# A change to a kernel

A Trainium2 kernel in raw Bass. Each change is traced through the code before it is run; then its result is given, and at the end why.

## The inputs

From the reference program:

~~~python
D_MODEL = 2048
BATCH = 1
SEQ = 512
DEPTH = 1
DEC_BATCH = 8
DEC_SEQ = 1
PAST_LEN = 2048
PAGE_SIZE = 128
D_POOL = D_MODEL // 2
POOL_WINDOWS = (2, 4, 8, 16)
N_POOL_GROUPS = len(POOL_WINDOWS)
POOL_GROUP = D_POOL // N_POOL_GROUPS
POOL_MAX = max(POOL_WINDOWS)
D_ATTN = D_MODEL - D_POOL
HEAD_DIM = 64
N_HEADS = D_ATTN // HEAD_DIM
DILATED_PATTERNS = ((128, 1), (512, 4), (2048, 16))
WIN_MAX = max(w for w, _ in DILATED_PATTERNS)
BAND_BLOCK = 128
D_IN = 2 * D_POOL + 4 * D_ATTN
RMS_EPS = 1e-6
kernel_name = 'hybrid_pool_dilated_swa_step'
_drawn_inputs = setup_inputs
def setup_inputs(seed: int = 0) -> dict:
    key = jax.random.key(seed)
    ks = jax.random.split(key, 12)
    l_win = min(WIN_MAX, PAST_LEN)
    f32 = jnp.float32
    return {
        'x_prompt': jax.random.normal(ks[0], (BATCH, SEQ, D_MODEL), f32),
        'x_sample': jax.random.normal(ks[1], (DEC_BATCH, DEC_SEQ, D_MODEL), f32),
        'state_pool': jax.random.normal(ks[2], (DEPTH, DEC_BATCH, POOL_MAX - 1, D_POOL), f32),
        'cache_k_win': jax.random.normal(ks[3], (DEPTH, DEC_BATCH, l_win, N_HEADS, HEAD_DIM), f32),
        'cache_v_win': jax.random.normal(ks[4], (DEPTH, DEC_BATCH, l_win, N_HEADS, HEAD_DIM), f32),
        'norm_g': 1.0 + 0.05 * jax.random.normal(ks[5], (DEPTH, D_MODEL), f32),
        'w_in': jax.random.normal(ks[6], (DEPTH, D_MODEL, D_IN), f32) * D_MODEL ** -0.5,
        'pool_w': jax.random.normal(ks[7], (DEPTH, N_POOL_GROUPS, POOL_GROUP, POOL_GROUP), f32) * POOL_GROUP ** -0.5,
        'pool_scale': 1.0 + 0.1 * jax.random.normal(ks[8], (DEPTH, D_POOL), f32),
        'w_out': jax.random.normal(ks[9], (DEPTH, D_POOL + D_ATTN, D_MODEL), f32) * (D_POOL + D_ATTN) ** -0.5,
        'final_norm_g': 1.0 + 0.05 * jax.random.normal(ks[10], (D_MODEL,), f32),
    }
def setup_inputs(seed=0):
    import zlib
    import numpy as np
    out = dict(_drawn_inputs(seed))
    spreads = {}
    factors = {}
    for name, (base, spread) in spreads.items():
        noise = np.random.default_rng([zlib.crc32(name.encode()), seed]).standard_normal(out[name].shape)
        drawn = base * np.exp(spread * noise) if base else spread * noise
        out[name] = __import__('jax').numpy.asarray(drawn.astype(out[name].dtype))
    for name, factor in factors.items():
        out[name] = (out[name] * factor).astype(out[name].dtype)
    return out
~~~

## The kernel

This version passes the check below. Parts that the changes do not touch are left out, as marked.

~~~python
from contextlib import ExitStack
import concourse.bass as bass
import numpy as np
from concourse import mybir
from concourse.alu_op_type import AluOpType as ALU
F32 = mybir.dt.float32
F32R = mybir.dt.float32r
ACT = mybir.ActivationFunctionType
AX_X = mybir.AxisListType.X
P = 128
D_MODEL = 2048
SEQ = 512
NB = 8
NT = SEQ + NB
HT = NT // 2
D_HALF = 1024
HEADS, E = 16, 64
PAIRS = HEADS // 2
# ... lines 19 to 22 left out
KT = D_MODEL // P
CHUNKS = ((0, 6), (6, 11), (11, 16))
CK = 6
SLOTS = 3
NCH = 18
COL_OF = (2048, 3072, 4096, 0, 1024, 5120)
# ... lines 29 to 34 stand in the diff
POS = sum(POS_T) + 1
POS_AT = ((0, 8), (8, 14), (14, POS))
LW = 16 + SEQ + 16 * NB
ARENA = 15760
# ... lines 39 to 42 left out
SPLIT_ORDER = (0, 1, 2, 11, 12, 15)
RELOADED = (0, 1, 2)
STAGED = (8, 9, 10, 3, 11, 12, 4, 5, 13, 14)
# ... lines 46 to 48 left out
LAST = D_MODEL - 2 * P
TAIL_CHUNKS = ((0, 6), (6, 12), (12, 16))
HP = 2 * P
HN = NT - HP
# ... lines 53 to 95 left out
def layer_step(nc, x_prompt, x_sample, state_pool, cache_k, cache_v, norm_g, w_in, pool_w,
               pool_scale, w_out, final_g, consts, y_prompt, y_sample, pool_state_p, k_win_p,
               v_win_p, pool_state_s, k_new, v_new):
    with ExitStack() as ctx:
# ... lines 100 to 103 left out
        def sem(name):
            return ctx.enter_context(nc.semaphore(name))
# ... lines 106 to 110 left out
        def cache_rows(c):
            rows = c.rearrange("l b r h e -> (l b) r (h e)")
            def every(lo, hi, step):
                return rows[:, lo:hi, :].rearrange("b (r s) x -> s b r x", s=step)[0]
# ... lines 115 to 119 left out
        k_sq_out = k_win_p.rearrange("l b (c p) h e -> (l b p) c (h e)", p=SQ)
        kn_out = k_new.rearrange("l b s h e -> (l b s) (h e)")
        vn_out = v_new.rearrange("l b s h e -> (l b s) (h e)")
        psp_out = pool_state_p.rearrange("l b s c -> (l b s) c")
        pss_out = pool_state_s.rearrange("l b s c -> (l b) s c")
        pss_in = state_pool.rearrange("l b s c -> (l b) s c")
        yp = y_prompt.rearrange("b (t p) d -> (b p) t d", p=P)
# ... lines 127 to 132 stand in the diff
        w_hi = sb("w_hi", [P, SLOTS, CK, P], F32R)
        w_lo = sb("w_lo", [P, SLOTS, CK, P], F32R)
        q_hl = sb("q_hl", [P, SEQ], F32R)
        k_hh = sb("k_hh", [P, SEQ], F32R)
        k_ll = sb("k_ll", [P, SEQ], F32R)
        pt_hi = sb("pt_hi", [P, QT, SEQ], F32R)
        pt_lo = sb("pt_lo", [P, QT, SEQ], F32R)
        v_hl = sb("v_hl", [P, QT, 4 * E], F32R)
        pooled_hi = sb("pooled_hi", [P, 2, NT], F32R)
        pooled_lo = sb("pooled_lo", [P, 2, NT], F32R)
        stg_hi = sb("stg_hi", [P, NT], F32R)
        stg_lo = sb("stg_lo", [P, NT], F32R)
# ... lines 145 to 154 left out
        def carver():
            at = [0]
            def take(n):
                at[0] += n
                assert at[0] <= ARENA, at[0]
                return arena[:, at[0] - n:at[0]]
            return take
        take = carver()
# ... lines 163 to 170 left out
        take = carver()
# ... lines 172 to 186 left out
        row_sq = [take(SQ) for _ in range(3)]
# ... lines 188 to 192 left out
        part_st, part_t = take(2 * SQ), take(2 * SQ)
        away, share, share_sq = take(SQ), take(SQ), take(SQ)
        own_share = take(2 * NB)
        t16 = take(16)
        u_sq, k_sq = take(2 * SQ), take(SEQ)
        mix_in = [kk[:, NT * i:NT * i + NT] for i in range(5)] + [z_q]
        take = carver()
        take(POS * P + NT)
# ... lines 201 to 210 stand in the diff
            return {11: z_gp[0], 12: z_gp[1], 15: attn}[i]
        def pooled_at(pr):
            return lev[2 - pr // 2 % 2][:, 16:16 + NT]
        def after_split(i):
            return SPLIT_ORDER.index(i) + 1
        ss, ms, sd, rstd = stat[:, 0:5], stat[:, 5:10], stat[:, 10:15], stat[:, 15:20]
        nmax, den, rden = stat[:, 20:24], stat[:, 24:28], stat[:, 28:32]
        least, den_s = part_st[:, 0:2], part_st[:, SQ:SQ + 2]
# ... lines 219 to 221 left out
        ps_t = bank("ps_t")
        ps_o = bank("ps_o")
        ps_m = bank("ps_m")
        x_banks = (pj[1][0], pj[1][1], ps_s, ps_t)
# ... lines 226 to 245 left out
        w_used = sem("w_used")
# ... lines 247 to 275 left out
        pool_mixed = sem("pool_mixed")
# ... lines 277 to 286 left out
        attn_gated, mixed = sem("attn_gated"), sem("mixed")
        pmix_st = sem("pmix_st")
        stg_hi_done, stg_split, stg_st = sem("stg_hi_done"), sem("stg_split"), sem("stg_st")
        mov_in = {i: sem(f"mov_in{i}") for i, k in enumerate(OUT_K) if k in STAGED}
        kn_st, vn_st, us_st, up_st = sem("kn_st"), sem("vn_st"), sem("us_st"), sem("up_st")
# ... lines 292 to 298 stand in the diff
        half_added, half_sq = sem("half_added"), sem("half_sq")
        half_sq_v = sem("half_sq_v")
        f_sum, f_ms, f_sd, f_rs, f_st = (
            sem("f_sum"), sem("f_ms"), sem("f_sd"), sem("f_rs"), sem("f_st"))
        f_out, f_out_a, f_out_s = sem("f_out"), sem("f_out_a"), sem("f_out_s")
        IN_TILES = 6 * PAIRS
        IN_CHUNKS = NCH * PAIRS
        OUT_CHUNKS = 3 * KT
        def due(step):
            pr, j = divmod(step, NCH)
            if pr > PAIRS:
                return ()
            late = ((pr - 1, j + NCH, PLANS[pr - 1]),) if pr > 0 else ()
            return late + (((pr, j, PLANS[pr]),) if pr < PAIRS else ())
        def chunk_of(n):
            if n < IN_CHUNKS:
# ... lines 315 to 340 left out
        def out_bank(d):
            return (ps_s, ps_o) if d == 2 else pj[d % 2 if d < 2 else (d + 1) % 2]
        def last_chunk(d):
            return IN_CHUNKS + OUT_N[d, 2]
# ... lines 345 to 351 left out
        def _(sp):
            def load_chunk(n):
                t, c = chunk_of(n)
                lo, hi = span_of(n)
                dst = w_raw[:, n % SLOTS, 0:hi - lo, :]
                if n >= SLOTS:
                    sp.wait_ge(w_lo_done, n - 2)
                if n < IN_CHUNKS:
                    at = COL_OF[t] + P * (n // NCH)
                    sp.dma_start(dst, wi[:, lo:hi, at:at + P]).then_inc(raw_in[n % SLOTS], 16)
                    return
                cols = slice(P * t, P * t + P)
                if n >= TAIL and c > 0:
                    for at, k, m in (((0, 8, 5), (5, 6, 1)), ((0, 7, 1), (1, 13, 3)))[c - 1]:
                        sp.dma_start(dst[:, at:at + m, :],
                                     wo[:, k:k + m, cols]).then_inc(raw_in[n % SLOTS], 16)
                elif c == 2:
                    sp.dma_start(dst[:, 0:2, :], wo[:, 6:8, cols]).then_inc(raw_in[n % SLOTS], 16)
                    sp.dma_start(dst[:, 2:5, :], wo[:, 13:16, cols]).then_inc(raw_in[n % SLOTS], 16)
                else:
                    at = OUT_K[lo]
                    sp.dma_start(dst, wo[:, at:at + hi - lo, cols]).then_inc(raw_in[n % SLOTS], 16)
# ... lines 374 to 376 left out
            for c in range(XP):
                cols = slice(x_cols[c], x_cols[c + 1])
                sp.dma_start(x_nat[:, :, cols], xp[:, :, cols]).then_inc(x_in[c], 16)
                if c % 2 == 0:
                    load_chunk(c // 2)
            def load_past(dst, rows, pr, t, done):
                lo = POS_AT[t][0]
                to = dst[:, P * lo:P * (lo + POS_T[t])].rearrange("p (s x) -> p s x", x=P)
                sp.dma_start(to, rows[t][:, :, P * pr:P * pr + P]).then_inc(done, 16)
            def spread_rows(pr, i):
                new_pos = slice(P * (POS - 1), P * POS)
                to = (q_rep, kk[:, new_pos], vv[:, new_pos])[i]
# ... lines 389 to 393 left out
                for a in range(SQS):
                    sp.dma_start(to[:, SQ * a:SQ * a + SQ],
                                 row_sq[i][SQ * a:SQ * a + NB, :].unsqueeze(1).to_broadcast(
                                     [NB, PARTS, SQ])).then_inc(row_in[i], 16)
# ... lines 398 to 405 left out
            def reload(i):
                k = OUT_K[i]
                r = RELOADED.index(i)
                if r == 0:
                    sp.wait_ge(pmix_st, 16 * len(RELOADED))
                    sp.wait_ge(kq_sum, 3 * PAIRS)
                sp.dma_start(mix_in[r], mix_dram[k]).then_inc(mix_back[r], 16)
            def load_split(i):
                k = OUT_K[i]
                c = 0 if i < 6 else (1 if i < 11 else 2)
                sp.wait_ge(stg_st, 32 * len(STAGED))
# ... lines 417 to 422 stand in the diff
                sp.dma_start(x_res[q][:, 0:SEQ].rearrange("p (t x) -> p t x", t=QT),
                             xp[:, :, cols]).then_inc(xr_in[q], 16)
                sp.dma_start(x_res[q][0:NB, SEQ:SEQ + P], xs[:, cols]).then_inc(xr_in[q], 16)
                sp.dma_start(x_res[q][:, SEQ + P:SEQ + 2 * P],
                             final_g[cols].partition_broadcast(P)).then_inc(xr_in[q], 16)
            for step in range(IN_CHUNKS + OUT_CHUNKS):
                if step + 3 < IN_CHUNKS + OUT_CHUNKS:
                    load_chunk(step + 3)
                for pr, j, p in due(step):
# ... lines 432 to 444 left out
                    if j == 14:
                        sp.wait_ge(v_nat_c, pr + 1)
                        sp.dma_start(v_out[:, :, P * pr:P * pr + P],
                                     v_nat.rearrange("p (t x) -> p t x", t=QT)).then_inc(kv_st, 16)
                    if j == p.kn + 3:
                        sp.wait_ge(k_turned, pr + 1)
                        for a in range(SQS):
                            at = P * pr + SQ * a
                            sp.dma_start(k_sq_out[:, :, at:at + SQ],
                                         k_sq[SQ * a:SQ * a + SQ, :].rearrange(
                                             "p (c x) -> p c x", x=SQ)).then_inc(kv_st, 16)
                n = step - IN_CHUNKS
                if n == -4:
                    for r in range(3):
                        reload(RELOADED[r])
                for i in {-1: (3, 4, 5), 0: (6, 7, 8), 1: (9, 10), 2: (13, 14)}.get(n, ()):
                    load_split(i)
                if n == 7:
                    sp.wait_ge(m_split, len(SPLIT_ORDER))
                    sp.wait_ge(kv_st, KV_ST * PAIRS)
                    for e in range(3):
# ... lines 466 to 476 stand in the diff
                sp.dma_start(yp[:, 2, lo:hi], y[:, 2, lo:hi]).then_inc(f_st, 16)
                sp.wait_ge(f_out_a, i + 1)
                if last:
# ... lines 480 to 483 left out
            sp.dma_start(ys_out, y_s[0:NB, :]).then_inc(f_st, 16)
# ... lines 485 to 491 left out
                    if i == 3:
                        sp.wait_ge(f_out, 5 + 3 * b + 3)
                    sp.dma_start(yp[:, b, lo:hi], y[:, b, lo:hi]).then_inc(f_st, 16)
# ... lines 495 to 501 stand in the diff
            def keep_busy(n):
                for _ in range(n):
                    pe.matmul(ps_s[:, 0:HT], mov_lo[:, KT - 1, 0:P], mov_lo[:, KT - 1, 0:HT],
# ... lines 505 to 509 left out
            pe.transpose(ps_m[:, 0:KT], g_rows[0:KT, :], ident[0:KT, 0:KT]).then_inc(g_turned, 1)
# ... lines 511 to 524 left out
            def chunk(n):
                t, c = chunk_of(n)
                if n < IN_CHUNKS:
                    dst = pj[t % 2]
                    if c == 0:
                        pe.wait_ge(tile_out, 6 * (n // NCH) + t + 1)
                else:
                    dst = out_bank(t)
                    if c == 0 and t < 2:
                        pe.wait_ge(tile_out, IN_TILES + t + 1)
                    elif c == 0 and t == 2:
                        pe.wait_ge(pool_mixed, PAIRS)
                        pe.wait_ge(o_done, 2 * PAIRS)
                    elif c == 0:
                        pe.wait_ge(yt_done, t - 1)
# ... lines 540 to 543 left out
                if n >= IN_CHUNKS and c == 2:
                    order = (13, 14, 11, 12, 15)
                for k in order:
# ... lines 547 to 550 left out
                    if n >= IN_CHUNKS and t < 3:
                        if k in mov_in:
                            pe.wait_ge(mov_in[k], 32)
                        else:
                            pe.wait_ge(m_split, after_split(k))
# ... lines 556 to 562 stand in the diff
                        for i in range(2, 6):
                            turn_x(i)
                    if n < 3 and 2 <= k < KT - 4:
                        turn_x(k + 4)
                    if n == 5 and k == 13:
                        pe.wait_ge(rs_done, 4)
                        for i in range(QT):
                            turn(ps_s[:, P * i:P * i + P], rstd[:, i:i + 1].to_broadcast([P, P]))
                        turn(ps_m[:, 0:NB], rstd[0:NB, QT:QT + 1].to_broadcast([NB, P]),
                             NB).then_inc(rs_turned, 1)
                mm.then_inc(w_used, 1)
            def half_chunk(d, c):
                n = IN_CHUNKS + OUT_N[d, c]
                if c == 0:
                    pe.wait_ge(yt_done, d - 1)
                pe.wait_ge(w_lo_done, n + 1)
                lo, hi = TAIL_CHUNKS[c]
                for k in range(lo, hi):
                    whi, wlo = (w[:, k - lo, :] for w in w_at(n))
                    for i, (w, m) in enumerate(((whi, mov_hi), (whi, mov_lo), (wlo, mov_hi))):
                        mm = pe.matmul(out_bank(d)[0][:, 0:HN], w, m[:, k, HP:NT],
                                       start=(k == 0 and i == 0), stop=(k == KT - 1 and i == 2))
                if c == 2:
                    mm.then_inc(half_done, 1)
            def row_chunk(b, c):
                lo, hi = TAIL_CHUNKS[c]
                for k in range(lo, hi):
                    whi, wlo = (w[:, k - lo, :] for w in w_both(c))
                    for i, (m, w) in enumerate(((mov_hi, whi), (mov_lo, whi), (mov_hi, wlo))):
                        mm = pe.matmul(out_bank(KT - 2 + b)[1][:, 0:HP],
                                       m[:, k, P * b:P * b + P], w,
                                       start=(k == 0 and i == 0), stop=(k == KT - 1 and i == 2))
                if c == 2:
                    mm.then_inc(half_done, 1)
            def turn(dst, src, n=P):
                return pe.transpose(dst, src, ident[0:n, 0:n])
            def score(pr, h, u):
                pe.wait_ge(qk_split, 2 * pr + h + 1)
                if u == 0 and h == 0 and pr >= 2 and pr % 2 == 0:
                    pe.wait_ge(pool_mixed, pr)
# ... lines 603 to 606 left out
                for i, at in UNITS[u]:
# ... lines 608 to 610 left out
                    mm = pe.matmul(ps_s[:, at:at + n], q_hl[:, P * i:P * i + P], k_ll[:, 0:n],
                                   start=False, stop=True)
                mm.then_inc(scores, 1)
            def turn_p(pr, h, u):
# ... lines 615 to 618 left out
                elif pr >= 2 and pr % 2 == 0:
                    pe.wait_ge(pool_mixed, pr)
# ... lines 621 to 625 left out
            def pv(pr, h):
# ... lines 627 to 631 left out
                if h == 0 and pr > 0:
                    pe.wait_ge(mixed, pr)
                for j in range(QT):
# ... lines 635 to 637 left out
                    mm = pe.matmul(ps_o[:, P * j:SEQ], v, pt_lo[:, j, P * j:SEQ], start=False,
                                   stop=(j == QT - 1))
                mm.then_inc(pv_done, 1)
            def pool_mix(g, dt):
# ... lines 642 to 645 left out
                if dt == 1:
                    pe.wait_ge(pool_mixed, 2 * g + 1)
                for ct in range(2):
                    whi = pw_hi[:, ct, P * dt:P * dt + P]
                    wlo = pw_lo[:, ct, P * dt:P * dt + P]
                    for i, (w, m) in enumerate(((whi, pooled_hi), (whi, pooled_lo),
                                                (wlo, pooled_hi))):
                        for h, dst in enumerate((ps_s, ps_t)):
                            mm = pe.matmul(dst[:, 0:HT], w, m[:, ct, HT * h:HT * h + HT],
                                           start=(ct == 0 and i == 0), stop=(ct == 1 and i == 2))
                mm.then_inc(tile_done, 1)
            def attention(pr, j, p):
# ... lines 658 to 668 left out
                if j == 10:
                    pe.wait_ge(tile_out, 6 * pr + 5)
                    if pr > 0:
                        pe.wait_ge(v_nat_c, pr)
                        pe.wait_ge(o_done, 2 * pr)
                        pe.wait_ge(mixed, pr)
                    pe.wait_ge(st_in, 16 * pr + 16)
                    n = NB * HIST
                    turn(ps_o[:, 0:n], st_nat[0:n, :], n).then_inc(st_t, 1)
                    for t in range(QT):
                        tr = turn(ps_m[:, P * t:P * t + P], z_v[:, P * t:P * t + P])
# ... lines 680 to 684 left out
                if j == p.av:
                    pe.wait_ge(own_done, pr + 1)
                    pe.wait_ge(av_done, pr + 1)
                    if pr < PAIRS - 1:
                        pe.wait_ge(o_done, 2 * pr + 2)
                    else:
# ... lines 691 to 706 stand in the diff
                        turn_x(k)
                    keep_busy(8)
                    pe.sem_inc(w_used, 1)
                if step < IN_CHUNKS + OUT_N[KT - 2, 0]:
# ... lines 711 to 732 stand in the diff
                    if b == 0 and c == 0:
                        turn_half(KT - 1)
        @block.scalar
        def _(act):
            def split_hi(n):
# ... lines 738 to 740 left out
                if n >= TAIL and c == 1:
                    act.wait_ge(w_used, TAIL)
                elif 3 <= n < TAIL:
                    act.wait_ge(w_used, n - 1)
                act.activation(w_at(n)[0][:, 0:hi - lo, :], w_raw[:, n % SLOTS, 0:hi - lo, :],
                               ACT.Copy).then_inc(w_hi_done, 1)
            def square_x(t):
# ... lines 748 to 750 left out
                act.activation(junk_l[t % 2], x_nat[:, t, :], ACT.Square,
                               accum_out=ss_x[:, t, 0:1]).then_inc(sq_a, 1)
# ... lines 753 to 756 left out
            act.activation(mov_hi[:, :, SEQ:NT], xg_smp.rearrange("p (k b) -> p k b", k=KT),
                           ACT.Copy).then_inc(x_hi_done, 1)
            for k in range(KT):
# ... lines 760 to 762 left out
                if k < 2:
                    own = slice(0, 2) if k == 0 else slice(2, CK)
                    act.wait_ge(raw_in[0], 16)
                    act.activation(w_hi[:, 0, own, :], w_raw[:, 0, own, :],
                                   ACT.Copy).then_inc(first_hi if k == 0 else w_hi_done, 1)
                if k in (5, 10):
                    split_hi(k // 5)
            def qk_hi(pr, h):
                own, other = own_other(h)
# ... lines 772 to 774 left out
                act.activation(q_hl[own, :], z_q[own, 0:SEQ], ACT.Copy).then_inc(qk_hi_done, 1)
                act.activation(k_hh[own, :], z_k[own, 0:SEQ], ACT.Copy).then_inc(qk_hi_done, 1)
                act.activation(k_hh[other, :], z_k[own, 0:SEQ], ACT.Copy).then_inc(qk_hi_done, 1)
            def exps(pr, h, u):
                for i, at in UNITS[u]:
# ... lines 780 to 782 left out
                    act.activation(pb_, pb_, ACT.Exp, scale=-1.0, bias=nmax[:, i:i + 1],
                                   accum_out=den[:, i:i + 1]).then_inc(exped, 1)
# ... lines 785 to 800 left out
            def side(pr, h):
                own, other = own_other(h)
# ... lines 803 to 842 left out
            def late(pr, j, p):
# ... lines 844 to 847 left out
                if pr % 2 == 1 and j - 2 in p.mix:
                    dt = p.mix.index(j - 2)
                    if pr - 1 + dt in STAGED:
                        act.wait_ge(pool_mixed, pr + dt)
# ... lines 852 to 875 left out
                if j == 2 and pr % 2 == 1:
                    act.wait_ge(pw_in, 16 * (pr // 2) + 16)
                    act.activation(pw_hi[:, :, :], pw_raw, ACT.Copy).then_inc(pw_hi_done, 1)
# ... lines 879 to 897 left out
            def branch_hi(i):
                if i in RELOADED:
                    r = RELOADED.index(i)
                    act.wait_ge(mix_back[r], 16)
                elif i == 15:
                    act.wait_ge(mixed, PAIRS)
                else:
                    act.wait_ge(pool_mixed, PAIRS - 12 + i)
# ... lines 906 to 921 stand in the diff
                    n = P if t < QT else NB
# ... lines 923 to 935 stand in the diff
                    act.activation(rstd_bc[:, SEQ:NT], ps_m[:, 0:NB], ACT.Copy).then_inc(rstd_in, 1)
                for pr, j, p in due(step):
                    early(pr, j, p)
                if 0 < step < IN_CHUNKS + OUT_CHUNKS - 2:
                    split_hi(step + 2)
                if step == 1:
                    act.wait_ge(g_turned, 2)
                    act.activation(x_smp[0:NB, :], x_smp[0:NB, :], ACT.Square,
                                   accum_out=ss_x[0:NB, QT, 0:1]).then_inc(sq_p, 1)
                    square_x(0)
                if step == 2:
                    square_x(1)
                if step == 3:
# ... lines 949 to 951 left out
                for pr, j, p in due(step):
                    late(pr, j, p)
                n = step - IN_CHUNKS
# ... lines 955 to 960 left out
                    for i in (11, 12):
                        branch_hi(i)
                if n == 4:
# ... lines 964 to 981 stand in the diff
            act.activation(sd[:, 2:5], ms[:, 2:5], ACT.Sqrt).then_inc(f_sd, 1)
            act.wait_ge(f_rs, 4)
            for lo, hi in zip(Y_AT, Y_AT[1:-1] + (LAST,)):
                act.activation(y[:, 3, lo:hi], y[:, 3, lo:hi], ACT.Copy,
                               scale=rstd[:, 3:4]).then_inc(f_out_a, 1)
            act.activation(y_s[0:NB, 0:LAST], y_s[0:NB, 0:LAST], ACT.Copy,
                           scale=rstd[0:NB, QT:QT + 1]).then_inc(f_out_a, 1)
            for b in range(2):
                act.wait_ge(half_added, 3 + 2 * b)
                act.wait_ge(half_sq, 1 + b)
                act.activation(sq_wide[:, 0:P], y[:, b, LAST:LAST + P], ACT.Square,
                               accum_out=ss_y[:, b, KT - 2:KT - 1]).then_inc(half_sq, 1)
# ... lines 994 to 1000 left out
        def _(pool):
            for c in range(XP):
                pool.wait_ge(x_in[c], 16)
                cols = slice(x_cols[c], x_cols[c + 1])
# ... lines 1005 to 1012 left out
            def send_k_row(pr):
                pool.wait_ge(row_in[1], 16 * SQS * (pr + 1))
                pool.dma_start(kn_out[:, P * pr:P * pr + P], kk[0:P:PARTS, new_pos]).then_inc(kn_st, 16)
            def send_v_row(pr):
                pool.wait_ge(row_in[2], 16 * SQS * (pr + 1))
                pool.dma_start(vn_out[:, P * pr:P * pr + P], vv[0:P:PARTS, new_pos]).then_inc(vn_st, 16)
            def send_split(k):
                pool.wait_ge(stg_split, STAGED.index(k) + 1)
                pool.dma_start(hi_dram[k], stg_hi[:, :].bitcast(F32)).then_inc(stg_st, 16)
                pool.dma_start(lo_dram[k], stg_lo[:, :].bitcast(F32)).then_inc(stg_st, 16)
            def send_u(pr):
                pool.wait_ge(u_turned, pr + 1)
                for a in range(SQS):
                    cols = slice(P * pr + SQ * a, P * pr + SQ * a + SQ)
                    lo, hi = SQ * a, SQ * a + SQ
                    pool.dma_start(pss_out[:, HIST - 1, cols],
                                   u_sq[lo:lo + NB, SQ:2 * SQ]).then_inc(us_st, 16)
                    pool.dma_start(psp_out[:, cols], u_sq[hi - HIST:hi, 0:SQ]).then_inc(up_st, 16)
            for pr in range(PAIRS):
                if pr > 0:
                    g = pr // 2 - 1
                    if pr % 2 == 0:
                        for dt in range(2):
# ... lines 1036 to 1038 left out
                            pool.wait_ge(pool_mixed, 2 * g + dt + 1)
                            pool.dma_start(mix_dram[2 * g + dt], z_gp[dt]).then_inc(pmix_st, 16)
# ... lines 1041 to 1046 left out
        def _(dve):
# ... lines 1048 to 1080 left out
            for k in range(KT):
# ... lines 1082 to 1086 left out
                if k < 2:
                    own = slice(0, 2) if k == 0 else slice(2, CK)
# ... lines 1089 to 1103 left out
            def qk_lo(pr, h):
                own, other = own_other(h)
# ... lines 1106 to 1123 left out
            def bias_unit(pr, h, u):
# ... lines 1125 to 1129 left out
                for i, at in UNITS[u]:
                    n = P * (i + 1)
                    dve.tensor_tensor_reduce(out=pbuf[r % 2][:, at:at + n],
                                             in0=ps_s[:, at:at + n], in1=nbias[:, SEQ - n:SEQ],
                                             scale=1.0, scalar=3e38, op0=ALU.add, op1=ALU.min,
                                             accum_out=nmax[:, i:i + 1]).then_inc(biased, 1)
# ... lines 1136 to 1148 left out
            def head_out(pr, h):
                own, other = own_other(h)
# ... lines 1151 to 1169 left out
            def sample_bias(pr):
                sbt = tab[:, C_SB:C_SB + POS * HEADS].rearrange("p (s h) -> p s h", h=HEADS)
                dve.wait_ge(kq_sum, 3 * pr + 3)
                for h in range(2):
                    o = dve.tensor_tensor_reduce(out=ns_s[:, h::2], in0=sc_s[:, h::2],
                                                 in1=sbt[:, :, 2 * pr + h], scale=1.0, scalar=3e38,
                                                 op0=ALU.add, op1=ALU.min,
                                                 accum_out=least[:, h:h + 1])
# ... lines 1178 to 1189 left out
            def add_positions(pr, i, to, n, other):
                out = av if to is None else vv[:, P * to:P * (to + n)]
                to = to or 0
# ... lines 1193 to 1252 left out
            def pick_heads(pr):
                dve.wait_ge(av_sum, pr + 1)
                dve.wait_ge(ga_gate, pr + 1)
                for h in range(2):
                    own = slice(E * h, E * h + E)
# ... lines 1258 to 1260 left out
            def level(pr, i):
                src = lev[0] if i == 0 else lev[1 + (i - 1) % 2]
                dst = lev[1 + i % 2]
# ... lines 1264 to 1352 left out
            def late(pr, j, p):
# ... lines 1354 to 1405 left out
                if j == p.ur:
                    dve.wait_ge(tile_out, 6 * pr + 6)
                    if pr > 0:
                        dve.wait_ge(us_st, 16 * SQS * pr)
                        dve.wait_ge(up_st, 16 * SQS * pr)
                    dve.transpose(u_sq[:, 0:SQ], lev[0][:, 16 + SEQ - SQ:16 + SEQ])
                    dve.transpose(u_sq[:, SQ:2 * SQ].rearrange("p (a b) -> p a b", b=NB),
                                  lev[0][:, 31 + SEQ:LW:16].unsqueeze(1).to_broadcast(
                                      [P, SQ // NB, NB])).then_inc(u_turned, 1)
# ... lines 1415 to 1447 left out
                                             op1=ALU.mult).then_inc(ga_gate, 1)
                if j == p.gate + 1:
                    dve.wait_ge(ga_gate, pr + 1)
# ... lines 1451 to 1470 stand in the diff
                dve.tensor_tensor(ys, ys, gf.unsqueeze(1).to_broadcast([P, QT, P]), ALU.mult)
                dve.tensor_tensor(yss, yss, gf[0:NB, :], ALU.mult).then_inc(y_scaled, 1)
            for step in range(IN_CHUNKS + OUT_CHUNKS):
                for pr, j, p in due(step):
                    early(pr, j, p)
# ... lines 1476 to 1482 stand in the diff
                    dve.tensor_reduce(ss_x[:, 3, 0:1], junk_p, AX_X, ALU.add).then_inc(ss_done, 1)
                if step == 3:
                    dve.wait_ge(sq_a, 3)
                    dve.wait_ge(ss_done, 1)
# ... lines 1487 to 1495 left out
                for pr, j, p in due(step):
                    late(pr, j, p)
                n = step - IN_CHUNKS
                if n == 3:
                    for i in (11, 12):
                        branch_lo(i)
                if n == 4:
                    branch_lo(15)
# ... lines 1504 to 1510 stand in the diff
                rows_from, smp_from = ((ps_t, ps_m), (ps_s, ps_o))[q]
                cols = slice(P * d, P * d + P)
                dve.wait_ge(half_turned, q + 1)
                dve.wait_ge(xr_in[d % 3], 48 * (d // 3) + 48)
                dve.tensor_tensor(
                    y[:, 2:4, cols], rows_from[:, 0:HP].rearrange("p (t x) -> p t x", t=2),
                    x_res[d % 3][:, HP:SEQ].rearrange("p (t x) -> p t x", t=2), ALU.add)
                dve.tensor_tensor(y_s[0:NB, cols], smp_from[0:NB, 0:P],
                                  x_res[d % 3][0:NB, SEQ:SEQ + P], ALU.add).then_inc(half_added, 1)
            def row_add(b, d):
                c = P * (d - (KT - 2))
                dve.wait_ge(half_done, 3 + b)
                dve.tensor_tensor(y[:, b, P * d:P * d + P], out_bank(KT - 2 + b)[1][:, c:c + P],
                                  x_res[d % 3][:, P * b:P * b + P],
                                  ALU.add).then_inc(half_added, 1)
            def half_square():
                dve.wait_ge(half_added, 2)
                src = y[:, 3, LAST:D_MODEL]
                dve.tensor_tensor_reduce(out=sq_wide_v, in0=src, in1=src, scale=1.0, scalar=0.0,
                                         op0=ALU.mult, op1=ALU.add,
                                         accum_out=ss_y[:, 3, KT - 2:KT - 1])
                src = y_s[0:NB, LAST:D_MODEL]
                dve.tensor_tensor_reduce(out=sq_smp_v, in0=src, in1=src, scale=1.0, scalar=0.0,
                                         op0=ALU.mult, op1=ALU.add,
                                         accum_out=ss_y[0:NB, QT, KT - 2:KT - 1]
                                         ).then_inc(half_sq_v, 1)
            def row_square(b):
                dve.wait_ge(half_added, 4 + 2 * b)
                dve.wait_ge(half_sq_v, 1 + b)
                src = y[:, b, LAST + P:D_MODEL]
                dve.tensor_tensor_reduce(out=sq_wide_v[:, 0:P], in0=src, in1=src, scale=1.0,
                                         scalar=0.0, op0=ALU.mult, op1=ALU.add,
                                         accum_out=ss_y[:, b, KT - 1:KT]).then_inc(half_sq_v, 1)
            def root(i, own):
# ... lines 1545 to 1547 left out
                dve.tensor_reduce(ss[:, own], ss_y[:, own, :], AX_X, ALU.add).then_inc(f_sum, 1)
# ... lines 1549 to 1593 left out
def kernel(**inputs):
# ... lines 1595 to 1598 left out
    for name in INS:
        a = np.ascontiguousarray(inputs[name])
        arrays[f"in_{name}"] = a
        args.append(nc.dram_tensor(f"in_{name}", a.shape, mybir.dt.from_np(a.dtype),
                                   kind="ExternalInput").ap())
# ... lines 1604 to 1610 left out
~~~

## The check

Each version is built for the chip and then run in the instruction-level simulator with its race detector on. The run must end, and the outputs must be finite and agree with the reference within bounds. A version can fail by a data race, a semaphore race, a deadlock, NaN or inf, wrong values, a read of memory that it has not written, or a refusal by the build. The simulator fills memory that was never written with NaN and refuses most reads of bytes that still belong to an earlier tile. The race detector takes semaphore waits and drains, with what follows from them, as order. Queue order serves between TensorE's matmuls and transposes, except in the row-tile case below; on another engine it does not order a compute instruction's write after an earlier compute instruction's read, whatever the distance. It also counts as data races, when nothing orders them, two engines on one PSUM bank and 32-partition quadrant, reads included; two matmuls from different row tiles of one tiling mode into one bank and quadrant; and two Pool instructions in which different Q7 cores both read or both write the same 16 partitions, the cores being counted from each operand's start partition. A wait on an engine's compute instruction covers its earlier compute instructions. Most reads of SBUF or PSUM bytes last written under another tensor's name are refused, padding included.

## Change 1, to the kernel above

~~~diff
--- before.py
+++ after.py
@@ -29,6 +29,7 @@
 QT = SEQ // P
 SQ = 32
 SQS = P // SQ
+Y_ST = 32 * SQS
 KV_ST = 16 * (1 + SQS)
 PARTS = P // NB
 POS_T = (8, 6, 6)
@@ -127,6 +128,8 @@
         ys_out = y_sample.rearrange("b s d -> (b s) d")
         mix_dram = nc.dram_tensor("mix_scratch", [KT, P, NT], F32, kind="Internal").ap()
         hi_dram = nc.dram_tensor("hi_scratch", [KT, P, NT], F32, kind="Internal").ap()
+        y_dram = nc.dram_tensor("y_scratch", [KT - 2, SEQ, P], F32, kind="Internal").ap()
+        ys_dram = nc.dram_tensor("ys_scratch", [KT - 2, NB, P], F32, kind="Internal").ap()
         lo_dram = nc.dram_tensor("lo_scratch", [KT, P, NT], F32, kind="Internal").ap()
         mov_hi = sb("mov_hi", [P, KT, NT], F32R)
         mov_lo = sb("mov_lo", [P, KT, NT], F32R)
@@ -201,10 +204,10 @@
         x_res = [take(SEQ + 2 * P) for _ in range(3)]
         y = take(QT * D_MODEL).rearrange("p (t d) -> p t d", t=QT)
         y_s = take(D_MODEL)
-        y_t = [mix_in[0], mix_in[1]]
-        ss_y = mix_in[2][:, 0:5 * KT].rearrange("p (t d) -> p t d", t=5)
-        sq_junk, sq_wide = mix_in[3][:, 0:P], mix_in[3][:, P:3 * P]
-        sq_wide_v, sq_smp_v = mix_in[4][:, 0:2 * P], mix_in[5][0:NB, 0:2 * P]
+        take = carver()
+        y_sq = [take(SEQ + SQ) for _ in range(3)]
+        ss_y = take(5 * KT).rearrange("p (t d) -> p t d", t=5)
+        sq_junk, sq_wide, sq_wide_v, sq_smp_v = take(P), take(HP), take(HP), take(HP)[0:NB, :]
         def branch_tile(i):
             if i in RELOADED:
                 return mix_in[RELOADED.index(i)]
@@ -292,7 +295,8 @@
         kv_st, hist_st = sem("kv_st"), sem("hist_st")
         mix_back = [sem(f"mix_back{i}") for i in range(len(RELOADED))]
         m_hi_done, m_split = sem("m_hi_done"), sem("m_split")
-        yt_done, y_turned, y_added, y_sq = sem("yt_done"), sem("y_turned"), sem("y_added"), sem("y_sq")
+        yt_done, y_st, y_in = sem("yt_done"), sem("y_st"), sem("y_in")
+        y_added, y_squared = sem("y_added"), sem("y_squared")
         xr_in = [sem(f"xr_in{i}") for i in range(3)]
         y_scaled = sem("y_scaled")
         half_done, half_out, half_turned = sem("half_done"), sem("half_out"), sem("half_turned")
@@ -417,6 +421,22 @@
                 sp.wait_ge(w_used, IN_CHUNKS - 1 + c)
                 sp.dma_start(mov_hi[:, i, :].bitcast(F32), hi_dram[k]).then_inc(mov_in[i], 16)
                 sp.dma_start(mov_lo[:, i, :].bitcast(F32), lo_dram[k]).then_inc(mov_in[i], 16)
+            def send_tile(d):
+                src = y_sq[d % 3]
+                sp.wait_ge(yt_done, d + 1)
+                rows = y_dram[d].rearrange("(c r) x -> r c x", r=SQ)
+                for a in range(SQS):
+                    own = slice(SQ * a, SQ * a + SQ)
+                    sp.dma_start(rows[:, :, own], src[own, 0:SEQ].rearrange(
+                        "p (c x) -> p c x", x=SQ)).then_inc(y_st, 16)
+                    sp.dma_start(ys_dram[d][:, own],
+                                 src[SQ * a:SQ * a + NB, SEQ:SEQ + SQ]).then_inc(y_st, 16)
+            def load_rows(d):
+                cols = slice(P * d, P * d + P)
+                sp.wait_ge(y_st, Y_ST * (d + 1))
+                sp.dma_start(y[:, :, cols],
+                             y_dram[d].rearrange("(t p) x -> p t x", p=P)).then_inc(y_in, 16)
+                sp.dma_start(y_s[0:NB, cols], ys_dram[d]).then_inc(y_in, 16)
             def load_res(d):
                 q = d % 3
                 cols = slice(P * d, P * d + P)
@@ -466,11 +486,17 @@
                         load_res(e)
                 if n >= 0:
                     d, c = chunk_of(step)
-                    if c == 0 and d >= 4:
-                        sp.wait_ge(y_scaled, d - 3)
-                        load_res(d - 1)
-            sp.wait_ge(y_scaled, KT - 3)
-            load_res(KT - 1)
+                    for e in range(KT - 2):
+                        if step == last_chunk(e) + 2:
+                            send_tile(e)
+                        if step == last_chunk(e) + 4:
+                            load_rows(e)
+                    if c == 1 and d >= 5:
+                        sp.wait_ge(y_scaled, d - 4)
+                        load_res(d - 2)
+            for d in (KT - 2, KT - 1):
+                sp.wait_ge(y_scaled, d - 2)
+                load_res(d)
             for i, (lo, hi) in enumerate(zip(Y_AT, Y_AT[1:])):
                 last = i == len(Y_AT) - 2
                 sp.wait_ge(f_out, 4 if last else i + 1)
@@ -495,7 +521,8 @@
             sp.wait_ge(f_st, 16 * (2 * (len(Y_AT) - 1) + 1 + 2 * (len(ROW_AT) - 1)))
             for s, n in ((kv_st, KV_ST // 16 * PAIRS), (kn_st, PAIRS), (vn_st, PAIRS),
                          (us_st, SQS * PAIRS), (up_st, SQS * PAIRS), (hist_st, 1),
-                         (pmix_st, len(RELOADED)), (stg_st, 2 * len(STAGED))):
+                         (pmix_st, len(RELOADED)), (stg_st, 2 * len(STAGED)), (y_st, Y_ST // 16 * (KT - 2)),
+                         (y_in, 2 * (KT - 2))):
                 sp.wait_ge(s, 16 * n)
         @block.tensor
         def _(pe):
@@ -556,7 +583,10 @@
                     whi, wlo = (w[:, k - lo, :] for w in w_at(n))
                     for i, (w, m) in enumerate(((whi, mov_hi), (whi, mov_lo), (wlo, mov_hi))):
                         for h in range(2):
-                            mm = pe.matmul(dst[h][:, 0:HT], w, m[:, k, HT * h:HT * h + HT],
+                            own = slice(HT * h, HT * h + HT)
+                            if n >= IN_CHUNKS:
+                                own = (slice(0, HP), slice(HP, NT))[h]
+                            mm = pe.matmul(dst[h][:, 0:own.stop - own.start], w, m[:, k, own],
                                            start=(k == 0 and i == 0),
                                            stop=(c == 2 and k == KT - 1 and i == 2))
                     if n == 0 and k == 1:
@@ -691,16 +721,6 @@
                         pe.wait_ge(v_nat_c, PAIRS)
                     pe.matmul(av_bank(pr)[:, 0:2 * NB], av, own_share, start=True,
                               stop=True).then_inc(av_sum, 1)
-            def turn_y(d):
-                q = d % 2
-                pe.wait_ge(yt_done, d + 1)
-                if d == 0:
-                    pe.wait_ge(mixed, PAIRS)
-                else:
-                    pe.wait_ge(y_added, d)
-                for t in range(QT):
-                    turn(ps_t[:, P * t:P * t + P], y_t[q][:, P * t:P * t + P])
-                turn(ps_m[0:NB, 0:P], y_t[q][:, SEQ:NT]).then_inc(y_turned, 1)
             for step in range(IN_CHUNKS + OUT_CHUNKS):
                 if step == 0:
                     for k in range(2):
@@ -711,22 +731,20 @@
                     chunk(step)
                 for pr, j, p in due(step):
                     attention(pr, j, p)
-                for d in range(KT - 3):
-                    if step == last_chunk(d) + 1:
-                        turn_y(d)
             def turn_half(d):
                 q = d % 2
                 rows_to, smp_to = ((ps_t, ps_m), (ps_s, ps_o))[q]
                 pe.wait_ge(half_out, q + 1)
-                pe.wait_ge(y_added, KT - 2)
+                pe.wait_ge(pool_mixed, PAIRS)
+                pe.wait_ge(mixed, PAIRS)
                 for t in (0, 1):
-                    turn(rows_to[:, P * t:P * t + P], y_t[q][:, P * t:P * t + P])
-                turn(smp_to[0:NB, 0:P], y_t[q][:, HP:HN]).then_inc(half_turned, 1)
+                    turn(rows_to[:, P * t:P * t + P], y_sq[d % 3][:, P * t:P * t + P])
+                turn(smp_to[0:NB, 0:P], y_sq[d % 3][:, HP:HN]).then_inc(half_turned, 1)
             for d in (KT - 2, KT - 1):
                 for c in range(3):
                     half_chunk(d, c)
-                    if c == 0:
-                        turn_y(KT - 3) if d == KT - 2 else turn_half(KT - 2)
+                    if c == 0 and d == KT - 1:
+                        turn_half(KT - 2)
             for b in range(2):
                 for c in range(3):
                     row_chunk(b, c)
@@ -906,16 +924,6 @@
                 c = 0 if i < 6 else (1 if i < 11 else 2)
                 act.wait_ge(w_used, IN_CHUNKS - 1 + c)
                 act.activation(mov_hi[:, i, :], branch_tile(i), ACT.Copy).then_inc(m_hi_done, 1)
-            def y_out(d):
-                q = d % 2
-                act.wait_ge(w_used, last_chunk(d) + 2)
-                if d == 0:
-                    act.wait_ge(m_split, len(SPLIT_ORDER))
-                if d >= 2:
-                    act.wait_ge(y_turned, d - 1)
-                lo, hi = out_bank(d)
-                act.activation(y_t[q][:, 0:HT], lo[:, 0:HT], ACT.Copy)
-                act.activation(y_t[q][:, HT:NT], hi[:, 0:HT], ACT.Copy).then_inc(yt_done, 1)
             def y_square(d):
                 act.wait_ge(y_added, d + 1)
                 for t in range(QT + 1):
@@ -923,13 +931,10 @@
                     cols = slice(P * d, P * d + P)
                     src = y[:, t, cols] if t < QT else y_s[0:NB, cols]
                     if not (d == 0 and t == 0):
-                        act.wait_ge(y_sq, 5 * d + t)
+                        act.wait_ge(y_squared, 5 * d + t)
                     act.activation(sq_junk[0:n, :], src, ACT.Square,
-                                   accum_out=ss_y[0:n, t, d:d + 1]).then_inc(y_sq, 1)
+                                   accum_out=ss_y[0:n, t, d:d + 1]).then_inc(y_squared, 1)
             for step in range(IN_CHUNKS + OUT_CHUNKS):
-                for d in range(KT - 2):
-                    if step == last_chunk(d) + 1:
-                        y_out(d)
                 if step == 5:
                     act.wait_ge(rs_turned, 1)
                     act.activation(rstd_bc[:, 0:SEQ], ps_s[:, :], ACT.Copy)
@@ -964,18 +969,18 @@
                     branch_hi(15)
                     act.activation(stat[:, 36:37], stat[:, 35:36], ACT.Sqrt)
                 for d in range(KT - 2):
-                    if step == last_chunk(d) + 2:
+                    if step == last_chunk(d) + 5:
                         y_square(d)
             def half_evict(d):
                 q = d % 2
                 act.wait_ge(half_done, q + 1)
-                act.wait_ge(y_turned, d - 1)
-                act.activation(y_t[q][:, 0:HN], out_bank(d)[0][:, 0:HN],
+                act.wait_ge(y_st, Y_ST * (d - 2))
+                act.activation(y_sq[d % 3][:, 0:HN], out_bank(d)[0][:, 0:HN],
                                ACT.Copy).then_inc(half_out, 1)
             half_evict(KT - 2)
             half_evict(KT - 1)
             act.wait_ge(half_added, 2)
-            act.wait_ge(y_sq, 5 * (KT - 2))
+            act.wait_ge(y_squared, 5 * (KT - 2))
             act.activation(sq_wide, y[:, 2, LAST:D_MODEL], ACT.Square,
                            accum_out=ss_y[:, 2, KT - 2:KT - 1]).then_inc(half_sq, 1)
             act.wait_ge(f_ms, 1)
@@ -1451,20 +1456,33 @@
                     dve.wait_ge(o_done, 2 * pr + 2)
                     dve.tensor_tensor(attn[:, 0:SEQ], attn[:, 0:SEQ], z_ga[:, 0:SEQ],
                                       ALU.mult).then_inc(attn_gated, 1)
+            def turn_out(d):
+                to = y_sq[d % 3]
+                lo, hi = out_bank(d)
+                dve.wait_ge(w_used, last_chunk(d) + 2)
+                if d == 0:
+                    dve.wait_ge(m_split, len(SPLIT_ORDER))
+                if d >= 3:
+                    dve.wait_ge(y_st, Y_ST * (d - 2))
+                dve.transpose(to[:, 0:HP], lo[:, 0:HP])
+                dve.transpose(to[:, HP:SEQ], hi[:, 0:HP])
+                dve.transpose(to[:, SEQ:SEQ + SQ].rearrange("p (a b) -> p a b", b=NB),
+                              hi[:, HP:HN].unsqueeze(1).to_broadcast(
+                                  [P, SQ // NB, NB])).then_inc(yt_done, 1)
             def add_res(d):
                 q = d % 3
                 if d == 0:
                     for s, n in ((kn_st, 1), (vn_st, 1), (us_st, SQS), (up_st, SQS)):
                         dve.wait_ge(s, 16 * n * PAIRS)
-                dve.wait_ge(y_turned, d + 1)
+                dve.wait_ge(y_in, 32 * d + 32)
                 dve.wait_ge(xr_in[q], 48 * (d // 3) + 48)
                 cols = slice(P * d, P * d + P)
-                dve.tensor_tensor(y[:, :, cols], ps_t[:, :].rearrange("p (t x) -> p t x", t=QT),
+                dve.tensor_tensor(y[:, :, cols], y[:, :, cols],
                                   x_res[q][:, 0:SEQ].rearrange("p (t x) -> p t x", t=QT), ALU.add)
-                dve.tensor_tensor(y_s[0:NB, cols], ps_m[0:NB, 0:P],
+                dve.tensor_tensor(y_s[0:NB, cols], y_s[0:NB, cols],
                                   x_res[q][0:NB, SEQ:SEQ + P], ALU.add).then_inc(y_added, 1)
             def scale_y(d):
-                dve.wait_ge(y_sq, 5 * d + 5)
+                dve.wait_ge(y_squared, 5 * d + 5)
                 gf = x_res[d % 3][:, SEQ + P:SEQ + 2 * P]
                 cols = slice(P * d, P * d + P)
                 ys, yss = y[:, :, cols], y_s[0:NB, cols]
@@ -1476,7 +1494,9 @@
                 if 0 < step < IN_CHUNKS + OUT_CHUNKS - 2:
                     split_lo(step + 2)
                 for d in range(KT - 2):
-                    if step == last_chunk(d) + 2:
+                    if step == last_chunk(d) + 1:
+                        turn_out(d)
+                    if step == last_chunk(d) + 5:
                         add_res(d)
                 if step == 2:
                     dve.wait_ge(sq_pm, XP)
@@ -1504,7 +1524,7 @@
                     dve.wait_ge(m_split, len(SPLIT_ORDER))
                     dve.memset(ss_y, 0.0).then_inc(cleared, 1)
                 for d in range(KT - 2):
-                    if step == last_chunk(d) + 3:
+                    if step == last_chunk(d) + 6:
                         scale_y(d)
             def half_add(d):
                 q = d % 2
~~~

### Trace

1. Hunks in order.
- `Y_ST = 32 * SQS` = 128: eight DMAs of 16 per tile.
- DRAM scratch `y_dram`, `ys_dram`.
- The arena is carved again from 0: `y_sq` ×3, `ss_y`, four square scratches; `y_t` goes.
- Semaphores `y_st`, `y_in`, `y_squared`; `y_turned` goes.
- SP: `send_tile`, `load_rows`, called at `last_chunk(e) + 2` and `+ 4`; `load_res` moves to c == 1.
- The final SP waits gain `y_st`, `y_in`.
- PE: output chunks split 256/264; `turn_y` removed; `turn_half` waits `pool_mixed`, `mixed`.
- ACT: `y_out` removed; `y_square` at +5; `half_evict` waits `y_st`.
- DVE: `turn_out` at +1, `add_res` at +5, `scale_y` at +6.

2. Space. `y_sq` takes 3·544 = 1632 columns, `ss_y` 80, the scratches 128+3·256 = 896: 2608 in all. The third carving skipped `POS * P + NT` = 21·128+520 = 3208 columns, so this stays below `x_res` and `y`. It covers the bytes of `mix_in[0]` to `mix_in[4]`, the reloaded ones among them. `turn_out(0)` waits `m_split` at its full count, and the memset of `ss_y` does too, so the reloaded branches have been consumed.

3. Is the transposed layout right? A 32×32 block transpose gives row 32a+r, column 32c+x the channel 32a+x of token 32c+r. `rows` is `"(c r) x -> r c x"` restricted to channels 32a..32a+31, and the source is `src[own]` seen as `p (c x)`. These agree. For samples, eight tokens repeat four times over 32 columns, and rows 32a..32a+7 are sent: eight tokens, 32 channels. Scratch DRAM is written completely for each d: 512·128 and 8·128. The values hold.

4. Operands. The Vector engine may read 4-byte PSUM elements, and the Trainium skill's PSUM page permits that access; output is SBUF. Widths 256, 256 and 32 are multiples of 32. The matmul widths 256 and 264 fit one 512-column bank, and slices 0:256, 256:520 cover all tokens.

5. `y_sq` reuse. `turn_out(3)` writes slot 0 after `y_st >= 128`, intended to mean tile 0 was sent. Tail: `half_evict(14)` uses slot 2 after 128·12, tile 11; `half_evict(15)` uses slot 0 after 128·13, tile 12. The slot arithmetic is right, provided `y_st` counts are unambiguous.

6. `y_st` on an ordinary run of tiles (three successive chunks each), with L = `last_chunk(d)`: SP sends tile d at L+2, waits its full 128·(d+1) in `load_rows(d)` at L+4, and sends tile d+1 at L+5. So each send follows completion of the previous one. For tiles 0 to 2 the order is in `OUT_N`, whose lines are left out; if their last chunks lie close together, sends would overlap before the wait. That is not decided here.

7. Does `y_in` have the same gate? `load_rows(d)` issues two DMAs, each `.then_inc(y_in, 16)`, at SP step L+4. `load_rows(d+1)` issues two more on the same semaphore at L+7. The reader is DVE: `dve.wait_ge(y_in, 32 * d + 32)` in `add_res(d)` at DVE step L+5. For d = 6 the wait is 224, with tile 7's DMAs capable of raising the same count.

8. What could order `load_rows(d+1)` after that wait? Its own wait is `y_st >= 128*(d+2)`, which follows `turn_out(d+1)` at DVE step L+4, before `add_res(d)`. At SP step L+7, `load_chunk(L+10)` waits `w_lo_done >= L+8`, which is the split of chunk L+7. DVE does that in `split_lo(step + 2)` at step L+5, and the loop prints it before `add_res`. So this wait also stops just short.

9. The remaining SP wait is at c == 1. At L+5 the chunk is (d+2, 1): `y_scaled >= d-2`, meaning `scale_y(d-3)`. The next, (d+3, 1), is at L+8, after the load, and asks only for `scale_y(d-2)`. Nothing up to L+7 implies that `add_res(d)` passed its wait. Queue order on SP does not help: the Trainium skill's DMA page says DMA completion is not FIFO per issuing engine, and that two DMAs in flight on one semaphore can satisfy a wait before the earlier one has landed. The wait at 32d+32 can therefore be met by different increments. For contrast, `xr_in` is split three ways.

10. Guards on the first write of `y`. `add_res(0)` still waits `kn_st`, `vn_st`, `us_st`, `up_st`, but `load_rows(0)` now writes `y` from SP earlier, with none of those waits. If `y`'s first 128 columns of a row tile overlie a row still being sent by Pool, that is a data race. The carving of `vv` and its neighbours is left out, so the overlap is unproved.

11. Deadlock check. `add_res(d)` at DVE L+5 needs `load_res(d)`, issued at SP L+5, which needs `scale_y(d-3)` from DVE step L-3; SP's `load_chunk(L+8)` needs a split from DVE L+3. No cycle. The last `scale_y(13)` falls on output step 41+6 = 47, the final one. After the loop `load_res(14)` and `(15)` wait 12 and 13 of `y_scaled`, both reached.

12. Removed waits in `turn_half`. `ps_t`/`ps_m` are covered by `pool_mixed` and `mixed`; `ps_s`/`ps_o` of tile 2 by `yt_done`, which `half_chunk` waits at `d - 1`. These close.

13. Ranking. The `y_in` count is ambiguous on every ordinary tile but the last from printed lines alone. The unguarded `load_rows(0)` depends on unseen addresses and would be a data race met slightly earlier. The forecast is a semaphore race on `y_in` (possibly on `y_st` first, if the early tiles interleave).

Verdict before the run: it fails with a semaphore race (chance of passing: 9 in 100).

### Result

The version failed with a semaphore race.

~~~text
SemaphoreRace: SP (I-724) waits for semaphore $225 y_st >= 128, which can be met by SP (I-702) (incremented it to 16), SP (I-703) (incremented it to 32), SP (I-704) (incremented it to 48), SP (I-705) (incremented it to 64), SP (I-706) (incremented it to 80), SP (I-707) (incremented it to 96), SP (I-708) (incremented it to 112), SP (I-709) (incremented it to 128) and also by SP (I-713) (incremented it to 144), SP (I-714) (incremented it to 160), SP (I-715) (incremented it to 176), SP (I-716) (incremented it to 192), SP (I-717) (incremented it to 208), SP (I-718) (incremented it to 224), SP (I-719) (incremented it to 240), SP (I-720) (incremented it to 256): on hardware the wait may pass after either.
~~~

## Trying a fix

Step 6 foresaw it: I-724 is the `y_st >= 128` wait of `load_rows(0)`; I-702 to I-709 send tile 0, and I-713 to I-720 send tile 1 before that wait. Steps 7 to 9 show the same slip on `y_in`, and step 10 the missing waits of `load_rows(0)`. One semaphore per slot, counted 128 plus 32, mends both counts.

~~~diff
--- before.py
+++ after.py
@@ -31,4 +31,5 @@
 SQS = P // SQ
 Y_ST = 32 * SQS
+Y_ALL = Y_ST + 32
 KV_ST = 16 * (1 + SQS)
 PARTS = P // NB
@@ -296,5 +297,6 @@
         mix_back = [sem(f"mix_back{i}") for i in range(len(RELOADED))]
         m_hi_done, m_split = sem("m_hi_done"), sem("m_split")
-        yt_done, y_st, y_in = sem("yt_done"), sem("y_st"), sem("y_in")
+        yt_done = sem("yt_done")
+        y_st = [sem(f"y_st{i}") for i in range(3)]
         y_added, y_squared = sem("y_added"), sem("y_squared")
         xr_in = [sem(f"xr_in{i}") for i in range(3)]
@@ -429,13 +431,16 @@
                     own = slice(SQ * a, SQ * a + SQ)
                     sp.dma_start(rows[:, :, own], src[own, 0:SEQ].rearrange(
-                        "p (c x) -> p c x", x=SQ)).then_inc(y_st, 16)
+                        "p (c x) -> p c x", x=SQ)).then_inc(y_st[d % 3], 16)
                     sp.dma_start(ys_dram[d][:, own],
-                                 src[SQ * a:SQ * a + NB, SEQ:SEQ + SQ]).then_inc(y_st, 16)
+                                 src[SQ * a:SQ * a + NB, SEQ:SEQ + SQ]).then_inc(y_st[d % 3], 16)
             def load_rows(d):
                 cols = slice(P * d, P * d + P)
-                sp.wait_ge(y_st, Y_ST * (d + 1))
+                if d == 0:
+                    for s, n in ((kn_st, 1), (vn_st, 1), (us_st, SQS), (up_st, SQS)):
+                        sp.wait_ge(s, 16 * n * PAIRS)
+                sp.wait_ge(y_st[d % 3], Y_ALL * (d // 3) + Y_ST)
                 sp.dma_start(y[:, :, cols],
-                             y_dram[d].rearrange("(t p) x -> p t x", p=P)).then_inc(y_in, 16)
-                sp.dma_start(y_s[0:NB, cols], ys_dram[d]).then_inc(y_in, 16)
+                             y_dram[d].rearrange("(t p) x -> p t x", p=P)).then_inc(y_st[d % 3], 16)
+                sp.dma_start(y_s[0:NB, cols], ys_dram[d]).then_inc(y_st[d % 3], 16)
             def load_res(d):
                 q = d % 3
@@ -522,6 +527,6 @@
             for s, n in ((kv_st, KV_ST // 16 * PAIRS), (kn_st, PAIRS), (vn_st, PAIRS),
                          (us_st, SQS * PAIRS), (up_st, SQS * PAIRS), (hist_st, 1),
-                         (pmix_st, len(RELOADED)), (stg_st, 2 * len(STAGED)), (y_st, Y_ST // 16 * (KT - 2)),
-                         (y_in, 2 * (KT - 2))):
+                         (pmix_st, len(RELOADED)), (stg_st, 2 * len(STAGED)),
+                         *((s, Y_ALL // 16 * len(range(i, KT - 2, 3))) for i, s in enumerate(y_st))):
                 sp.wait_ge(s, 16 * n)
         @block.tensor
@@ -975,5 +980,5 @@
                 q = d % 2
                 act.wait_ge(half_done, q + 1)
-                act.wait_ge(y_st, Y_ST * (d - 2))
+                act.wait_ge(y_st[d % 3], Y_ALL * (d // 3))
                 act.activation(y_sq[d % 3][:, 0:HN], out_bank(d)[0][:, 0:HN],
                                ACT.Copy).then_inc(half_out, 1)
@@ -1464,5 +1469,5 @@
                     dve.wait_ge(m_split, len(SPLIT_ORDER))
                 if d >= 3:
-                    dve.wait_ge(y_st, Y_ST * (d - 2))
+                    dve.wait_ge(y_st[d % 3], Y_ALL * (d // 3))
                 dve.transpose(to[:, 0:HP], lo[:, 0:HP])
                 dve.transpose(to[:, HP:SEQ], hi[:, 0:HP])
@@ -1475,5 +1480,5 @@
                     for s, n in ((kn_st, 1), (vn_st, 1), (us_st, SQS), (up_st, SQS)):
                         dve.wait_ge(s, 16 * n * PAIRS)
-                dve.wait_ge(y_in, 32 * d + 32)
+                dve.wait_ge(y_st[d % 3], Y_ALL * (d // 3 + 1))
                 dve.wait_ge(xr_in[q], 48 * (d // 3) + 48)
                 cols = slice(P * d, P * d + P)
~~~

Each slot's stores complete before its loads, and both before `turn_out(d + 3)`, which follows `add_res(d)` on DVE. So each later increment follows the wait or the increments it counted. The totals are 5, 5 and 4 tiles of 160. One more semaphore is used. The Pool waits now precede the first write of `y`. Risks are an arena reader in left-out lines or a second race hidden until now; the early spacing of tiles appears safe. Chance of passing: 76 in 100.

The patched version passed the check.

The pass bears out the slot counts, since tile 3's sends wait on `turn_out(3)`; it was not run on a chip. The patch cures the fault. The counts in `turn_out` and `half_evict` include the older tile's loads, but this adds no order: `add_res` has waited for those loads on DVE, and `y_square` follows it on ACT through `y_added`. SP also stops for the four Pool counts in `load_rows(0)`; whether `y` needs that guard rests on the left-out carving. "I-713 to I-720 send tile 1" guesses at the left-out `OUT_N`; the message names no tile.

## Why change 1 failed

The deciding rule is the message's: the wait "may pass after either". The Trainium skill's DMA page agrees: with two DMAs in flight on one semaphore, a later one's engine completions can fill an earlier one's count. Before the change no such count existed: `turn_y` took each tile through PSUM on `yt_done` and `y_turned`, with no DMA between.

A chip could be harmed: `load_rows(0)` may read `y_dram` before all of it has landed (not run).

The trace in hindsight. The mechanism was reached, but the headline named `y_in`, while the message names `y_st`; step 13 had this only as "possibly on `y_st` first". Step 6 left tiles 0 to 2 open because `OUT_N` is left out; the result settles that two tiles' sends overlap, likely those of tiles 0 and 1. The counts of steps 7 to 9 hold when recounted: 32·6+32 = 224, and the `w_lo_done` wait of L+8 is met by a split printed before `add_res`. That second fault was not reported, as the run stopped at the first; the patched version removes it by counting the loads on the slot's own semaphore. Step 10 rested on left-out carving and stays unproved: the patched version puts those waits in `load_rows(0)` as well.

To carry over. When a change sends several tiles by DMA on one semaphore, list every DMA that can raise the count before each wait passes, the irregular first tiles included; a cumulative count identifies a tile only if each later increment is ordered after the wait, or after the increments that the wait counted.
